# A change to a kernel

A Trainium2 kernel in raw Bass. Each change is traced through the code before it is run; then its result is given, and at the end why.

## The inputs

From the reference program:

~~~python
D_MODEL = 2048
BATCH = 1
SEQ = 256
DEPTH = 2
N_MIXERS = 2
PLE_DIM = 256
CONV_K = 31
FFN_CONV_K = 3
D_FF = 5632
DIFF_HEAD_DIM = 128
DIFF_HEADS = D_MODEL // (2 * DIFF_HEAD_DIM)
Q_BLOCK = 128
N_CONV_LAYERS = (DEPTH + 1) // 2
N_ATTN_LAYERS = DEPTH // 2
RMS_EPS = 1e-6
LN_EPS = 1e-5
MASK_VALUE = -1e30
kernel_name = "hybrid_conformer_conv_diff_attn_convffn"
_drawn_inputs = setup_inputs
def setup_inputs(seed: int = 0) -> dict:
    key = jax.random.key(seed)
    ks = jax.random.split(key, 32)
    D, F, dh = D_MODEL, D_FF, DIFF_HEAD_DIM
    na, nb = N_CONV_LAYERS, N_ATTN_LAYERS
    nrm = lambda k, shape, s: jax.random.normal(k, shape, jnp.float32) * s
    gain = lambda k, shape: 1.0 + 0.05 * jax.random.normal(k, shape, jnp.float32)
    return {
        "x": nrm(ks[0], (BATCH, SEQ, D), 1.0),
        "p": nrm(ks[1], (DEPTH, BATCH, SEQ, PLE_DIM), 1.0),
        "pre_mix_g": gain(ks[2], (DEPTH, D)),
        "post_mix_g": gain(ks[3], (DEPTH, D)),
        "conv_w_pw1": nrm(ks[4], (na, D, 2 * D), D ** -0.5),
        "conv_b_pw1": nrm(ks[5], (na, 2 * D), 0.02),
        "conv_w_dw": nrm(ks[6], (na, CONV_K, D), CONV_K ** -0.5),
        "conv_b_dw": nrm(ks[7], (na, D), 0.02),
        "conv_ln_g": gain(ks[8], (na, D)),
        "conv_ln_b": nrm(ks[9], (na, D), 0.02),
        "conv_w_pw2": nrm(ks[10], (na, D, D), D ** -0.5),
        "conv_b_pw2": nrm(ks[11], (na, D), 0.02),
        "attn_w_qkv": nrm(ks[12], (nb, D, 3 * D), D ** -0.5),
        "attn_lambda_q1": nrm(ks[13], (nb, dh), 0.1),
        "attn_lambda_k1": nrm(ks[14], (nb, dh), 0.1),
        "attn_lambda_q2": nrm(ks[15], (nb, dh), 0.1),
        "attn_lambda_k2": nrm(ks[16], (nb, dh), 0.1),
        "attn_subln_g": gain(ks[17], (nb, 2 * dh)),
        "attn_w_o": nrm(ks[18], (nb, D, D), D ** -0.5),
        "pre_ffn_g": gain(ks[19], (DEPTH, D)),
        "post_ffn_g": gain(ks[20], (DEPTH, D)),
        "ffn_w_in": nrm(ks[21], (DEPTH, D, 2 * F), D ** -0.5),
        "ffn_w_dw": nrm(ks[22], (DEPTH, FFN_CONV_K, 2 * F), FFN_CONV_K ** -0.5),
        "ffn_w_out": nrm(ks[23], (DEPTH, F, D), F ** -0.5),
        "ple_pre_g": gain(ks[24], (DEPTH, D)),
        "ple_w_gate": nrm(ks[25], (DEPTH, D, D), D ** -0.5),
        "ple_b_gate": nrm(ks[26], (DEPTH, D), 0.02),
        "ple_w_proj": nrm(ks[27], (DEPTH, PLE_DIM, D), PLE_DIM ** -0.5),
        "ple_post_g": gain(ks[28], (DEPTH, D)),
    }
def setup_inputs(seed=0):
    import zlib
    import numpy as np
    out = dict(_drawn_inputs(seed))
    spreads = {}
    factors = {'attn_lambda_q1': 64.0,
     'attn_lambda_k1': 54.752,
     'attn_subln_g': 2.691,
     'ple_pre_g': 4.48,
     'ple_b_gate': 24.143,
     'attn_lambda_q2': 6.281,
     'attn_lambda_k2': 6.853}
    for name, (base, spread) in spreads.items():
        noise = np.random.default_rng([zlib.crc32(name.encode()), seed]).standard_normal(out[name].shape)
        drawn = base * np.exp(spread * noise) if base else spread * noise
        out[name] = __import__('jax').numpy.asarray(drawn.astype(out[name].dtype))
    for name, factor in factors.items():
        out[name] = (out[name] * factor).astype(out[name].dtype)
    return out
~~~

## The kernel

This version passes the check below. Parts that the changes do not touch are left out, as marked.

~~~python
import math
from contextlib import ExitStack
import concourse.bass as bass
from concourse import mybir
F32 = mybir.dt.float32
F32R = mybir.dt.float32r
ALU = mybir.AluOpType
ACT = mybir.ActivationFunctionType
AX_X = mybir.AxisListType.X
P = 128
RING = 4
UNIT_KT = 2
UNIT_N = 512
PAIR_N = UNIT_N // 2
# ... lines 15 to 17 left out
class Tally:
    def __init__(self, sem):
        self.sem, self.n, self.loop = sem, 0, None
    def mark(self, ins):
        ins.then_inc(self.sem, 1)
        self.n += 1
    def value(self):
        return self.n if self.loop is None else self.loop[0] * self.loop[1] + self.n
    def enter(self, i, per):
        self.loop = (i, per, self.n)
    def leave(self, count):
        _, per, start = self.loop
        assert self.n - start == per, (self.n - start, per)
        self.n, self.loop = start + per * count, None
def plus(i, per, k):
    return k if i is None else i * per + k
def trunk(nc, t, out):
    D = t["x"].shape[2]
    T = t["x"].shape[1]
    FF = t["ffn_w_out"].shape[1]
    DEPTH = t["p"].shape[0]
    PLE = t["p"].shape[3]
    CK = t["conv_w_dw"].shape[1]
    FK = t["ffn_w_dw"].shape[1]
    DH = t["attn_lambda_q1"].shape[1]
    HEADS = D // (2 * DH)
    KT = D // P
    FT = FF // P
    HALVES = T // P
    NC = D // UNIT_N
    UPC = KT // UNIT_KT
    FUPC = FT // UNIT_KT
    PIECES = NC * HALVES
    assert (DH, HALVES, FK, PLE, UPC, FUPC, DEPTH) == (P, 2, 3, 2 * P, 8, 22, 2)
    LAMBDA_INIT = 0.8 - 0.6 * math.exp(-0.3 * 1)
    SCALE = DH ** -0.5
    CH_GLU, CH_FFN, CH_QK = D // PAIR_N, FF // PAIR_N, D // PAIR_N
    ACT_PAIRS = 5
    PE_TAPS = 17
    GRING = 12
    PAIRS = 2 * CH_GLU
    SUMMED = PAIRS - 3
# ... lines 60 to 68 stand in the diff
    made_before, chunks = {}, 0
    for name in place:
        stage = name.rstrip("01")
        if name == "pw2" or stage in ("down", "gate", "proj", "gates", "v", "wo"):
            made_before[name] = chunks
            chunks += {"gate": 1, "gates": NC - 1}.get(stage, NC)
    sets_before = {"up0": 0, "qk": CH_FFN, "up1": CH_FFN + CH_QK}
    ADD = {"mix0": 0, "ffn0": 1, "ple0": 2, "mix1": 3, "ffn1": 4, "ple1": 5}
    LEFT = {"ln": 0, "ffn0": 1, "ple0": 2, "mix1": 3, "attn": 4, "ffn1": 5, "ple1": 6}
    HNORM = {"mix0": 0, "ffn0": 1, "ple0": 2, "mix1": 3, "ffn1": 4, "ple1": 5}
# ... lines 79 to 88 left out
    nbytes = lambda shape: 4 * math.prod(shape[1:])
# ... lines 90 to 94 left out
    x_at = top[0]
# ... lines 96 to 100 left out
    ident = sb("ident", [P, P])
    ones = sb("ones", [P, P])
    p_rows = sb("p_rows", [P, HALVES, PLE])
    p_x = sb("p_x", [P, PLE // P, 2, T], F32R)
    stat = sb("stat", [P, HALVES, NC])
    hstat = sb("hstat", [P, HALVES, NC])
# ... lines 107 to 129 left out
    for layer in range(DEPTH):
# ... lines 131 to 140 left out
    def tenant(at, name, shape, dt=F32):
        assert at % 32 == 0
        return nc.alloc_sbuf_tensor_at(name, shape, dt, offset=at)
# ... lines 144 to 147 left out
    gain = tenant(work, "gain", [P, D])
# ... lines 149 to 156 left out
    vq = tenant(arena + 5 * SLOT, "vq", [P, KT, 2, T])
    wconv = tenant(arena + 13 * SLOT, "wconv", [P, n_of["conv"]])
    diag = tenant(arena + 13 * SLOT + SLOT // 2, "diag", [P, 2, P])
    products = tenant(arena + 16 * SLOT, "products", [P, ACT_PAIRS - 1, 2, T])
    glu = tenant(arena + 18 * SLOT, "glu", [P, 4, T])
    glu_gate = tenant(arena + 19 * SLOT, "glu_gate", [P, 2, T])
    nshift = tenant(arena + 19 * SLOT + SLOT // 2, "nshift", [P, T])
    inv_d = tenant(arena + 19 * SLOT + 3 * SLOT // 4, "inv_d", [P, P])
# ... lines 165 to 170 stand in the diff
    wg = tenant(raw_at, "wg", [P, GRING, UNIT_KT, UNIT_N])
    z = tenant(arena, "z", [P, HALVES, D])
    sig = tenant(arena + 9 * SLOT, "sig", [P, HALVES, UNIT_N])
    bias = tenant(arena + 14 * SLOT, "bias", [P, D])
    qk = tenant(arena, "qk", [P, HEADS, 4, T])
    v_sb = tenant(arena + 8 * SLOT, "v_sb", [P, HALVES, D])
    w_t = tenant(arena + 12 * SLOT, "w_t", [P, HEADS, 3, P])
    lam_rows = tenant(arena + 12 * SLOT, "lam_rows", [P, 4, P])
# ... lines 179 to 183 left out
    with ctx:
        def sem(name):
            return ctx.enter_context(nc.semaphore(name))
        ps = ctx.enter_context(nc.psum_tensor("ps", [P, 8, UNIT_N], F32))
        tiles = ps[:].rearrange("p b (k t) -> p (b k) t", t=T)
# ... lines 189 to 194 left out
        consts_landed = {name: sem(f"consts_landed_{name}") for name in ("first", "second", "pool")}
# ... lines 196 to 204 left out
        hstats_done = sem("hstats_done")
        var_ready = sem("var_ready")
        rstd_ready = sem("rstd_ready")
        hn_ready = sem("hn_ready")
        turned = sem("turned")
        x_hi = sem("x_hi")
# ... lines 211 to 246 left out
        first_tap = sem("first_tap")
        taps_done = sem("taps_done")
        silu_done = sem("silu_done")
        prod_done = sem("prod_done")
        mid_hi = sem("mid_hi")
# ... lines 252 to 257 stand in the diff
        scores_ready = sem("scores_ready")
        max_ready = sem("max_ready")
        exp_done = sem("exp_done")
        wts_ready = sem("wts_ready")
        wts_turned = sem("wts_turned")
        w_t_ready = sem("w_t_ready")
        pv_done = sem("pv_done")
        o_copied = sem("o_copied")
        ostats_done = sem("ostats_done")
        lam_sums = sem("lam_sums")
# ... lines 268 to 273 stand in the diff
            return u + 1
        def is_split(u):
            return u + RING + 1
        def raw_free(u):
            return u + 1
        def piece(n):
            c, half = divmod(n, HALVES)
            return c, half, slice(UNIT_N * c, UNIT_N * (c + 1))
# ... lines 282 to 310 left out
        def _(sp):
# ... lines 312 to 333 left out
            def projection(layer):
                wv = t["ple_w_proj"][layer].rearrange("(k p) n -> p k n", p=P)
                for c in range(NC):
                    u = place[f"proj{layer}"] + c
                    load(None, 0, u, [(raw[:, u % RING, q], wv[:, q, UNIT_N * c:UNIT_N * (c + 1)])
                                      for q in range(UNIT_KT)])
# ... lines 340 to 361 left out
            with sp.Fori(0, NC - 1) as i:
                for n in range(UPC):
                    u = UPC + n
                    load(i, UPC, u, [(raw[:, u % RING, q], wv[:, UNIT_KT * n + q, bass.ds(i * UNIT_N + UNIT_N, UNIT_N)])
                                     for q in range(UNIT_KT)])
            for layer in range(DEPTH):
                if layer == 1:
                    feature_stage("qk", t["attn_w_qkv"][0], 3, CH_QK)
                    token_stage("v", t["attn_w_qkv"][0, :, 2 * D:3 * D], UPC)
# ... lines 371 to 381 stand in the diff
                c, half, columns = piece(n)
                sp.wait_ge(h_updated, PIECES * ADD["ple1"] + n + 1)
                sp.dma_start(rows[:, half, columns], h[:, half, columns]).then_inc(out_stored, 16)
            sp.wait_ge(out_stored, 16 * PIECES)
        @block.gpsimd
        def _(pool):
            nc.gpsimd.memset(ident[:], 0.0).then_inc(pool_consts, 1)
# ... lines 389 to 394 left out
            nc.gpsimd.memset(inv_d[:], 1.0 / D).then_inc(pool_consts, 1)
# ... lines 396 to 399 left out
            def power(dst, src, n):
                powers[0] += 1
                pool.wait_ge(var_ready, powers[0])
                nc.gpsimd.tensor_tensor(dst, src, minus_half[:, 0:n], ALU.pow).then_inc(rstd_ready, 1)
            def load_gain(src):
                pool.dma_start(gain[:], src.partition_broadcast(P)).then_inc(gain_landed, 16)
# ... lines 406 to 416 left out
            for layer in range(DEPTH):
                if layer == 1:
# ... lines 419 to 421 left out
                    pool.wait_ge(h_updated, PIECES * (ADD["ple0"] + 1))
# ... lines 423 to 432 left out
                pool.wait_ge(mid_ready, CH_FFN * (layer + 1) + 1)
                load_gain(t["post_ffn_g"][layer])
                power(rstd[:], meansq[:], HALVES)
                pool.wait_ge(h_updated, PIECES * (ADD[f"ffn{layer}"] + 1))
# ... lines 437 to 444 left out
        def _(act):
# ... lines 446 to 448 left out
            act.sem_inc(hstats_done, 1)
            def split(i, per, first, n):
                for u in range(first, first + n):
                    act.wait_ge(landed[u % RING], plus(i, 32 * per // RING, 32 * (u // RING + 1)))
                    act.wait_ge(units_used, plus(i, per, slot_free(u)))
                    nc.scalar.copy(w_hi[:, u % RING], raw[:, u % RING]).then_inc(hi_split, 1)
            def chunk(i, per, first, post, tail=0, done=0):
                n = UPC - max(tail, 1)
                split(i, per, first + RING + done, n - done)
                post()
                split(i, per, first + RING + n, UPC - tail - n)
            def col(name, k=0):
                return cols[:, bass.ds(k + col_at[name], 1)]
            def h_squares(norm, add=None, pieces=range(PIECES)):
                for n in pieces:
                    c, half, columns = piece(n)
                    if add is None:
                        act.wait_ge(x_landed[c], 16)
                    else:
                        act.wait_ge(h_updated, PIECES * ADD[add] + n + 1)
                    act.wait_ge(hstats_done, PIECES * HNORM[norm] + n + 1)
                    nc.scalar.activation(h_sink[:], h[:, half, columns], ACT.Square,
                                         accum_out=hstat[:, half, c:c + 1]).then_inc(hstats_done, 1)
            def x_high(left, scale, kts=range(KT)):
# ... lines 473 to 479 stand in the diff
                    act.wait_ge(stats_done, k + (half + 1))
                    nc.scalar.activation(y_sink[:], source(half), ACT.Square,
                                         accum_out=stat[:, half, bass.ds(c, 1)]).then_inc(stats_done, 1)
            def new_h(add, left, scale, first):
                x_high(left, scale, range(KT // 2))
                h_squares(left, add, range(PIECES // 2))
                x_high(left, scale, range(KT // 2, KT))
                split(None, 0, first + RING, 2)
                h_squares(left, add, range(PIECES // 2, PIECES))
                split(None, 0, first + RING + 2, 2)
# ... lines 490 to 506 left out
            def gate_of(p):
# ... lines 508 to 515 left out
                nc.scalar.activation(glu_gate[:, q], source, ACT.Sigmoid, bias=col("conv_b_pw1", KT + p)).then_inc(gates_ready, 1)
# ... lines 517 to 539 left out
            for p in range(PAIRS):
                gate_of(p)
                first_taps(p)
                if p == 2:
                    square(0)
                    square(1)
                    for n in range(PE_TAPS):
                        nc.scalar.activation(tap_diag[:, n], ident[:], ACT.Copy,
                                             scale=wconv[:, (CK - PE_TAPS + n) * KT + PAIRS - 1:(CK - PE_TAPS + n) * KT + PAIRS]).then_inc(diags_made, 1)
# ... lines 549 to 560 left out
            for g in range(KT // 2):
                act.wait_ge(scaled, g + 1)
                for kt in range(2 * g, 2 * g + 2):
                    nc.scalar.activation(vq[:, kt, 0], vq[:, kt, 0], ACT.Silu, bias=col("conv_ln_b", kt),
                                         scale=col("conv_ln_g", kt)).then_inc(silu_ln, 1)
                act.wait_ge(silu_ln, 2 * g + 2)
                nc.scalar.copy(x[:, 2 * g:2 * g + 2, 0], vq[:, 2 * g:2 * g + 2, 0]).then_inc(x_hi, 2)
            def token_stage(name, add, biases=False, done=0):
                def post(i, c):
                    end = place[name] + UPC * (c + 1 if i is None else 1 + peeled)
                    def made(half):
                        if biases:
                            act.wait_ge(biased, c * HALVES + (half + 1))
# ... lines 574 to 582 left out
            for layer in range(DEPTH):
# ... lines 584 to 649 left out
                nc.scalar.copy(p_x[:, :, 0], tiles[:, 14:16]).then_inc(p_hi, 1)
                keep_rstd((3, 5)[layer])
                def up_chunk(i, c, s):
# ... lines 653 to 657 left out
                    act.wait_ge(mid_ready, c + (layer * CH_FFN + 1))
# ... lines 659 to 661 left out
                    for f in range(4):
                        ins = nc.scalar.activation(acc[:, f], ext[:, f, 0:T], ACT.Copy,
                                                   scale=col(f"ffn_tap{layer}0", c * 2 + (f if f < 2 else FT + f - 2)))
                    ins.then_inc(first_tap, 1)
                    ahead(1)
                    act.wait_ge(taps_done, c + (layer * CH_FFN + 1))
                    nc.scalar.activation(sil[:], acc[:, 0:2], ACT.Silu).then_inc(silu_done, 1)
                    ahead(2)
                    act.wait_ge(prod_done, c + (layer * CH_FFN + 1))
                    nc.scalar.copy(mid[:, bass.ds(c * 2, 2), 0], prod[:]).then_inc(mid_hi, 1)
# ... lines 672 to 675 left out
                def down_chunk(i, c, cc, last):
                    per, first = 2 * FUPC, place[f"down{layer}"] + FUPC * (c if i is None else cc)
                    split(i, per, first + 2 * RING, FUPC - RING - 1)
                    y_squares(c * HALVES + PIECES * ADD[f"ffn{layer}"], lambda half: ps[:, c * HALVES + half], c,
                              lambda half: wait_chunk(act, f"down{layer}", c, half, plus(i, per, used(first + FUPC))))
                    split(i, per, first + FUPC + RING - 1, 1 if last else 1 + RING)
                with act.Fori(0, NC // 2 - 1) as i:
                    for cc in range(2):
# ... lines 684 to 690 stand in the diff
                        nc.scalar.activation(sig[:, half], sig[:, half], ACT.Sigmoid).then_inc(sig_done, 1)
                def squares(c):
                    y_squares(c * HALVES + PIECES * ADD[f"ple{layer}"],
                              lambda half: z[:, half, bass.ds(c * UNIT_N, UNIT_N)], c,
# ... lines 695 to 714 stand in the diff
                if last:
                    gate(None, NC - 1, tail=RING)
        @block.vector
        def _(dve):
            dve.sem_inc(split_done, RING)
            dve.sem_inc(set_free, 2)
            dve.sem_inc(mid_ready, 1)
            step = Tally(dve_step)
            stats = [0]
            def split(i, per, first, n):
                for u in range(first, first + n):
                    dve.wait_ge(hi_split, plus(i, per, u + 1))
                    dve.wait_ge(units_used, plus(i, per, slot_free(u)))
                    nc.vector.tensor_tensor(w_lo[:, u % RING], raw[:, u % RING], w_hi[:, u % RING].bitcast(F32),
                                            ALU.subtract).then_inc(split_done, 1)
            def chunk(i, first, post, last=False, done=0):
                split(i, UPC, first + RING + done, UPC - 1 - done)
                post()
                if not last:
                    split(i, UPC, first + RING + UPC - 1, 1)
            def col(name, k=0):
                return cols[:, bass.ds(k + col_at[name], 1)]
            def inverse_root(partial, count):
                stats[0] += 1
                step.mark(nc.vector.tensor_reduce(ssum[:], partial[:], AX_X, ALU.add))
                dve.wait_ge(dve_step, step.value())
                nc.vector.tensor_scalar(meansq[:], ssum[:], 1.0 / count, RMS_EPS, ALU.mult, ALU.add).then_inc(var_ready, 1)
            def x_low(left, scale, kts=range(KT)):
# ... lines 743 to 757 stand in the diff
                    nc.vector.scalar_tensor_tensor(h[:, half, columns], source(c, half), rstd[:, half:half + 1],
                                                   h[:, half, columns], ALU.mult, ALU.add).then_inc(h_updated, 1)
            def new_h(source, left, scale, first):
                dve.wait_ge(dve_step, step.value())
                dve.wait_ge(rstd_ready, stats[0])
                residual(source, range(PIECES // 2))
                x_low(left, scale, range(KT // 2))
                split(None, 0, first + RING - 1, 1)
                residual(source, range(PIECES // 2, PIECES))
                x_low(left, scale, range(KT // 2, KT))
                split(None, 0, first + RING, 2)
                dve.wait_ge(hstats_done, PIECES * (HNORM[left] + 1) + 1)
                inverse_root(hstat, D)
                split(None, 0, first + RING + 2, 2)
                dve.wait_ge(rstd_ready, stats[0])
            def diagonals(source):
                for half in range(HALVES):
                    nc.vector.tensor_scalar(diag[:, half], ident[:], source(half), None, ALU.mult).then_inc(diag_ready, 1)
# ... lines 776 to 778 left out
            def add_bias(c, made, product, dst, scale=None):
                for half in range(HALVES):
                    made(half)
                    rows = bias[:, bass.ds(c * UNIT_N, UNIT_N)]
                    if scale is None:
                        ins = nc.vector.tensor_tensor(dst(half), product(half), rows, ALU.add)
                    else:
                        ins = nc.vector.scalar_tensor_tensor(dst(half), product(half), scale(half), rows, ALU.mult, ALU.add)
                    ins.then_inc(biased, 1)
            def banks(c, half):
# ... lines 789 to 791 left out
            for kt in range(KT):
                if kt % 2 == 0:
                    dve.wait_ge(x_turned, kt // 2 + 1)
                nc.vector.tensor_scalar(x32[:, kt], tiles[:, KT // 2 + kt % (KT // 2)], col("pre_mix_g", kt), None,
                                        ALU.mult).then_inc(x32_ready, 1)
            dve.wait_ge(hstats_done, PIECES * (HNORM["mix0"] + 1) + 1)
            inverse_root(hstat, D)
            dve.wait_ge(rstd_ready, stats[0])
# ... lines 800 to 802 left out
            def unscaled(p):
                wait_pair(dve, p)
                for f in (p, 2 + p):
                    ins = nc.vector.tensor_tensor(glu[:, f], ps[:, f, 0:T], rstd_all[:], ALU.mult)
                ins.then_inc(glu_scaled, 1)
            unscaled(0)
            for g in range(KT // 2):
                two = slice(2 * g, 2 * g + 2)
                nc.vector.tensor_tensor(xn[:, two], x32[:, two], rstd_tiles[:, 0:2], ALU.mult).then_inc(xn_ready, 2)
            dve.wait_ge(cols_ready, len(groups))
            nc.vector.tensor_scalar(lam[:, 6:8], cols[:, col_at["attn_subln_g"]:col_at["attn_subln_g"] + 2],
                                    1.0 - LAMBDA_INIT, None, ALU.mult).then_inc(pads_clear, 1)
            def gated(p):
# ... lines 816 to 818 left out
                nc.vector.scalar_tensor_tensor(u_ext[:, p, PAD:], a, col("conv_b_pw1", p), glu_gate[:, q],
                                               ALU.add, ALU.mult).then_inc(glu_done, 1)
            def convolve(p, taps):
# ... lines 822 to 826 left out
                for n, tap in enumerate(taps):
                    a = n % 2
                    if made[a] is not None:
                        dve.wait_ge(dve_step, made[a])
# ... lines 831 to 835 left out
                    if (n + 1) % each == 0 and 1 <= k < ACT_PAIRS - 1:
# ... lines 837 to 839 left out
                        nc.vector.tensor_tensor(sums, sums, products[:, k], ALU.add).then_inc(products_added, 1)
                dve.wait_ge(dve_step, step.value())
                dve.wait_ge(products_added, (ACT_PAIRS - 1) * p + ACT_PAIRS - 2)
            def join(p):
                both = acc2[:, p % 2]
                nc.vector.tensor_tensor(both, both, products[:, 0], ALU.add).then_inc(products_added, 1)
                dve.wait_ge(products_added, (ACT_PAIRS - 1) * (p + 1))
                if p == PAIRS - 1:
                    dve.wait_ge(pe_taps, 1)
                    step.mark(nc.vector.tensor_tensor(both[:, 0], ps[:, 6, 0:T], both[:, 0], ALU.add))
                    dve.wait_ge(dve_step, step.value())
                nc.vector.tensor_tensor(vq[:, p, 0], both[:, 0], both[:, 1], ALU.add).then_inc(v_done, 1)
            def add_up(p):
                if 1 <= p < SUMMED:
# ... lines 854 to 856 left out
                    nc.vector.tensor_tensor(vq_sum[:], vq[:, p], vq[:, 0] if p == 1 else vq_sum[:], ALU.add).then_inc(v_summed, 1)
            for p in range(PAIRS):
# ... lines 859 to 863 left out
                if p == 2:
                    dve.wait_ge(shift_ready, 1)
                    dve.wait_ge(v_done, 2)
                    nc.vector.tensor_tensor(vq[:, 0:2, 0], vq[:, 0:2, 0], nshift[:].unsqueeze(1).to_broadcast([P, 2, T]),
                                            ALU.add).then_inc(v_shifted, 1)
# ... lines 869 to 876 left out
            scale = ps[:, 7, 0:T].unsqueeze(1).to_broadcast([P, 2, T])
            def center(groups_of_two):
                for g in groups_of_two:
                    part = vq[:, 2 * g:2 * g + 2, 0]
                    nc.vector.tensor_tensor(part, part, mean, ALU.subtract).then_inc(centered, 1)
            def scale_up(g):
                dve.wait_ge(centered, g + 1)
                part = vq[:, 2 * g:2 * g + 2, 0]
                nc.vector.tensor_tensor(part, part, scale, ALU.mult).then_inc(scaled, 1)
            def low_of(g):
                tiles_of = slice(2 * g, 2 * g + 2)
                dve.wait_ge(x_hi, KT * LEFT["ln"] + 2 * (g + 1))
# ... lines 889 to 895 left out
            dve.wait_ge(dve_step, step.value())
            step.mark(nc.vector.tensor_tensor(ssum[:], ssum[:], ssum[:], ALU.mult))
            dve.wait_ge(dve_step, step.value())
            nc.vector.scalar_tensor_tensor(meansq[:], ps[:, 3:5, 0:1].rearrange("p a b -> p (a b)"), LN_EPS, ssum[:],
                                           ALU.add, ALU.subtract).then_inc(var_ready, 1)
# ... lines 901 to 946 left out
            for layer in range(DEPTH):
                if layer == 1:
                    new_h(z_pieces, "mix1", lambda kt: col("pre_mix_g", KT + kt), place["qk"])
                    rstd_diagonals()
                    def qk_chunk(i, c, s, last):
# ... lines 952 to 957 left out
                        dve.wait_ge(dve_step, step.value())
                        nc.vector.tensor_tensor(qk[:, c], qk[:, c], rstd_tiles, ALU.mult).then_inc(set_free, 1)
# ... lines 960 to 968 left out
                    for k in range(2):
                        nc.vector.tensor_tensor_reduce(lam_rows[:, 2 * k], lam_rows[:, 2 * k], lam_rows[:, 2 * k + 1], 1.0, 0.0,
                                                       ALU.mult, ALU.add, lam[:, k:k + 1]).then_inc(lam_sums, 1)
# ... lines 972 to 974 left out
                    dve.wait_ge(dve_step, step.value())
                    step.mark(nc.vector.tensor_scalar(lam[:, 5:6], lam[:, 4:5], -LAMBDA_INIT, None, ALU.add))
                    qk_chunk(None, CH_QK - 1, 1, True)
                    def maxima(a):
# ... lines 979 to 984 left out
                        dve.wait_ge(dve_step, step.value())
                        step.mark(nc.vector.tensor_reduce(nmax[:, b], score[:, b, :, 0:n], AX_X, ALU.max))
                        dve.wait_ge(dve_step, step.value())
                        nc.vector.tensor_scalar(nmax[:, b], nmax[:, b], -1.0, None, ALU.mult).then_inc(max_ready, 1)
                    def weights(a):
# ... lines 990 to 992 left out
                        dve.wait_ge(dve_step, step.value())
# ... lines 994 to 997 left out
                        dve.wait_ge(dve_step, step.value())
                        nc.vector.scalar_tensor_tensor(wts[:, b, 0:n], probs[:, 1, 0:n], coef[:, b, 1:2], wts[:, b, 0:n],
                                                       ALU.mult, ALU.add).then_inc(wts_ready, 1)
# ... lines 1001 to 1005 left out
                    def head_means(c):
# ... lines 1007 to 1009 left out
                        nc.vector.tensor_scalar(omean[:, mine], ostat[:, mine], 1.0 / (2 * DH), RMS_EPS, ALU.mult, ALU.add).then_inc(var_ready, 1)
                    def head_norm(c):
                        dve.wait_ge(rstd_ready, stats[0])
                        dve.wait_ge(o_copied, BPC * (c + 1))
                        for half in range(HALVES):
                            part = hn[:, half, UNIT_N * c:UNIT_N * (c + 1)].rearrange("p (a e) -> p a e", e=2 * DH)
                            nc.vector.tensor_tensor(part, part, orstd[:, 2 * c:2 * c + 2, half].unsqueeze(2).to_broadcast([P, 2, 2 * DH]),
                                                    ALU.mult).then_inc(hn_ready, 1)
# ... lines 1018 to 1051 left out
                def up_chunk(i, c, s):
# ... lines 1053 to 1056 left out
                    def taps(tap):
                        for f in range(4):
                            ins = nc.vector.scalar_tensor_tensor(
# ... lines 1060 to 1065 left out
                    part = ext[:, :, FK - 1:]
                    step.mark(nc.vector.tensor_tensor(part, ps[:, 4 * s:4 * s + 4, 0:T], part, ALU.add))
                    dve.wait_ge(dve_step, step.value())
                    nc.vector.tensor_tensor(part, part, rstd_tiles, ALU.mult).then_inc(set_free, 1)
# ... lines 1070 to 1072 left out
                    dve.wait_ge(dve_step, step.value())
# ... lines 1074 to 1076 left out
                    nc.vector.tensor_tensor(prod[:], sil[:], acc[:, 2:4], ALU.mult).then_inc(prod_done, 1)
# ... lines 1078 to 1082 left out
                dve.wait_ge(rstd_all_ready, (2, 4)[layer])
                with dve.Fori(0, CH_FFN // 2) as i:
                    step.enter(i, 4)
                    for s in range(2):
                        up_chunk(i, i * 2 + s, s)
                    step.leave(CH_FFN // 2)
# ... lines 1089 to 1106 stand in the diff
                            wait_chunk(dve, f"gate{layer}", 0, half, used(place[f"gate{layer}"] + UPC))
                        else:
                            end = place[f"gates{layer}"] + UPC * (c if i is None else 1)
                            wait_chunk(dve, f"gates{layer}", c - 1, half, plus(i, UPC, used(end)))
                    if i is not None or c:
# ... lines 1112 to 1118 stand in the diff
                        nc.vector.tensor_tensor(part, part, sig[:, half], ALU.mult).then_inc(z_done, 1)
                    times_gain(c * HALVES + PIECES * ADD[f"ple{layer}"], c,
                               lambda half: z[:, half, bass.ds(c * UNIT_N, UNIT_N)], i is None and c == NC - 1)
# ... lines 1122 to 1130 stand in the diff
                    step.leave(NC - 2)
                if not last:
                    chunk(None, place[f"gates{layer}"] + UPC * (NC - 2), lambda: gate_post(None, NC - 1), True)
                else:
                    split(None, 0, place[f"gates{layer}"] + UPC * (NC - 2) + RING, UPC - RING)
                    gate_post(None, NC - 1)
                    dve.wait_ge(dve_step, step.value())
                    dve.wait_ge(rstd_ready, stats[0])
                    residual(z_pieces, range(PIECES))
        @block.tensor
        def _(pe):
            pe.sem_inc(units_used, RING)
            mm = nc.tensor.matmul
            def turn(n_before, chunks):
                for c in chunks:
                    pe.wait_ge(hn_ready, n_before + HALVES * (c + 1))
                    for half in range(HALVES):
                        for kt in range(4 * c, 4 * c + 4):
# ... lines 1149 to 1154 stand in the diff
                        kt += 4 * c
                        if n == 0:
# ... lines 1157 to 1163 stand in the diff
                for half in range(HALVES):
                    ins = mm(ps[:, bank, P * half:P * (half + 1)], ones[:], diag[:, half], start=True, stop=True)
                ins.then_inc(spread, 1)
            def feature_chunk(i, per, name, s, c, left, n, between=None):
                def product(j, blocks):
                    u = place[name] + n * UPC + j
# ... lines 1170 to 1181 left out
                if i is None and n == 0:
                    early = 2
                    pe.wait_ge(x_ready, KT * LEFT[left] + 4)
                    for j in range(early):
                        product(j, (0, 1))
                for j in range(UPC):
                    if i is None and n == 0:
                        pe.wait_ge(x_ready, KT * LEFT[left] + max(2 * j + 2, KT // 2))
# ... lines 1190 to 1198 left out
            def token_unit(u, bank, kts, operand, start, stop):
                for half in range(HALVES):
                    for q, kt in enumerate(kts):
                        hi, lo = (operand[:, kt, a, P * half:P * (half + 1)] for a in range(2))
                        first, last = start and q == 0, stop and q == UNIT_KT - 1
                        mm(bank(half), hi, w_hi[:, u % RING, q], start=first, stop=False)
                        mm(bank(half), hi, w_lo[:, u % RING, q], start=False, stop=False)
                        ins = mm(bank(half), lo, w_hi[:, u % RING, q], start=False, stop=last)
                    if stop and half == 0:
                        ins.then_inc(half_made, 1)
                ins.then_inc(units_used, 1)
            def token_chunk(i, first, bank, left=None, between=lambda j: None, start_with=4):
                for j in range(UPC):
                    u = first + j
                    if left is not None:
                        pe.wait_ge(x_ready, KT * LEFT[left] + max(2 * j + 2, start_with))
                    pe.wait_ge(split_done, plus(i, UPC, is_split(u)))
                    token_unit(u, bank, (2 * j, 2 * j + 1), x, j == 0, j == UPC - 1)
                    between(j)
# ... lines 1218 to 1317 left out
            for layer in range(DEPTH):
# ... lines 1319 to 1403 left out
                feature_stage(f"up{layer}", f"ffn{layer}", CH_FFN, embedding_rows)
                with pe.Fori(0, NC // 2) as i:
                    for cc in range(2):
                        for j in range(FUPC):
                            u = place[f"down{layer}"] + cc * FUPC + j
                            if cc == 0:
# ... lines 1410 to 1425 stand in the diff
        "conv_ln_b", "conv_w_pw2", "conv_b_pw2", "attn_w_qkv", "attn_lambda_q1", "attn_lambda_k1",
        "attn_lambda_q2", "attn_lambda_k2", "attn_subln_g", "attn_w_o", "pre_ffn_g", "post_ffn_g", "ffn_w_in",
        "ffn_w_dw", "ffn_w_out", "ple_pre_g", "ple_w_gate", "ple_b_gate", "ple_w_proj", "ple_post_g"]
def kernel(**inputs):
    import numpy as np
# ... lines 1431 to 1442 left out
~~~

## The check

Each version is built for the chip and then run in the instruction-level simulator with its race detector on. The run must end, and the outputs must be finite and agree with the reference within bounds. A version can fail by a data race, a semaphore race, a deadlock, NaN or inf, wrong values, a read of memory that it has not written, or a refusal by the build. The simulator fills memory that was never written with NaN and refuses most reads of bytes that still belong to an earlier tile.

## Change 1, to the kernel above

~~~diff
--- before.py
+++ after.py
@@ -60,9 +60,9 @@
     SLOT_OF = (6, 10, 7, 11, 0, 4, 8, 1, 2, 3, 5, 9)
     place, UNITS = {}, 0
     for name, units in (("pw2", NC * UPC),
-                        ("up0", CH_FFN * UPC), ("down0", NC * FUPC), ("gate0", UPC), ("proj0", NC), ("gates0", (NC - 1) * UPC),
+                        ("up0", CH_FFN * UPC), ("down0", NC * FUPC), ("proj0", NC), ("gate0", UPC), ("gates0", (NC - 1) * UPC),
                         ("qk", CH_QK * UPC), ("v", NC * UPC), ("wo", NC * UPC),
-                        ("up1", CH_FFN * UPC), ("down1", NC * FUPC), ("gate1", UPC), ("proj1", NC), ("gates1", (NC - 1) * UPC)):
+                        ("up1", CH_FFN * UPC), ("down1", NC * FUPC), ("proj1", NC), ("gate1", UPC), ("gates1", (NC - 1) * UPC)):
         place[name] = UNITS
         UNITS += units
         assert units % RING == 0
@@ -165,6 +165,7 @@
     inv_p = tenant(arena + 19 * SLOT + 7 * SLOT // 8, "inv_p", [P, P])
     acc2 = tenant(arena + 20 * SLOT + SLOT // 2, "acc2", [P, 2, 2, T])
     vq_sum = tenant(arena + 21 * SLOT + SLOT // 2, "vq_sum", [P, 2, T])
+    y_kept = tenant(x_at + nbytes([P, KT, T]), "y_kept", [P, PIECES, UNIT_N])
     x32 = tenant(x_at, "x32", [P, KT, T])
     xn = tenant(x_at + nbytes([P, KT, T]), "xn", [P, KT, T])
     tap_diag = tenant(x_at, "tap_diag", [P, PE_TAPS, P])
@@ -252,6 +253,7 @@
         mid_ready = sem("mid_ready")
         biased = sem("biased")
         proj_ready = sem("proj_ready")
+        y_moved = sem("y_moved")
         sig_done = sem("sig_done")
         z_done = sem("z_done")
         v_ready = sem("v_ready")
@@ -268,6 +270,8 @@
         lam_exps = sem("lam_exps")
         dve_step = sem("dve_step")
         out_stored = sem("out_stored")
+        def turned_at(left, kt):
+            return (12, 0, 12, 4)[kt // 4] + kt % 4 if left in ("ple0", "ple1") else kt
         def used(u):
             return u + RING
         def slot_free(u):
@@ -371,11 +375,11 @@
                     token_stage("wo", t["attn_w_o"][0], UPC)
                 feature_stage(f"up{layer}", t["ffn_w_in"][layer], 2, CH_FFN)
                 token_stage(f"down{layer}", t["ffn_w_out"][layer], FUPC, 2)
+                projection(layer)
                 wv = t["ple_w_gate"][layer].rearrange("(k p) n -> p k n", p=P)
                 for j in range(UPC):
                     u = place[f"gate{layer}"] + j
                     load(None, 0, u, [(raw[:, u % RING, q], wv[:, UNIT_KT * j + q, 0:UNIT_N]) for q in range(UNIT_KT)])
-                projection(layer)
                 token_stage(f"gates{layer}", t["ple_w_gate"][layer][:, UNIT_N:], UPC)
             rows = out[0].rearrange("(h p) n -> p h n", p=P)
             for n in range(PIECES):
@@ -473,7 +477,7 @@
                 for kt in kts:
                     if kt % 4 == 0:
                         act.wait_ge(turned, PIECES * (LEFT[left] - 1) + kt // 2 + 2)
-                    nc.scalar.activation(x[:, kt, 0], tiles[:, kt], ACT.Copy, scale=scale(kt)).then_inc(x_hi, 1)
+                    nc.scalar.activation(x[:, kt, 0], tiles[:, turned_at(left, kt)], ACT.Copy, scale=scale(kt)).then_inc(x_hi, 1)
             def y_squares(k, source, c, made):
                 for half in range(HALVES):
                     made(half)
@@ -684,7 +688,6 @@
                         down_chunk(i, i * 2 + cc, cc, False)
                 down_chunk(None, NC - 2, 0, False)
                 down_chunk(None, NC - 1, 1, True)
-                new_h(f"ffn{layer}", f"ple{layer}", lambda kt: col("ple_pre_g", layer * KT + kt), place[f"gate{layer}"])
                 def sigmoid(c):
                     for half in range(HALVES):
                         act.wait_ge(biased, c * HALVES + (HALVES * NC * (layer + 1) + half + 1))
@@ -695,20 +698,34 @@
                               lambda half: act.wait_ge(z_done, c * HALVES + (PIECES * layer + half + 1)))
                 def project(c):
                     act.wait_ge(units_used, used(place[f"proj{layer}"] + c + 1))
-                    b = (2 * c + 2) % (2 * NC)
+                    b = 2 + 2 * (c % 2)
                     nc.scalar.copy(z[:, :, UNIT_N * c:UNIT_N * (c + 1)], ps[:, b:b + 2]).then_inc(proj_ready, 1)
+                gain_of = lambda kt: col("ple_pre_g", layer * KT + kt)
+                first = place[f"gate{layer}"]
+                split(None, 0, first, 1)
+                project(0)
+                split(None, 0, first + 1, 1)
+                x_high(f"ple{layer}", gain_of, range(0, 4))
+                project(1)
+                x_high(f"ple{layer}", gain_of, range(4, 8))
+                h_squares(f"ple{layer}", f"ffn{layer}", range(0, 4))
+                split(None, 0, first + 2, 1)
+                project(2)
+                split(None, 0, first + 3, 1)
+                project(3)
+                x_high(f"ple{layer}", gain_of, range(8, KT))
+                split(None, 0, first + RING, 2)
+                h_squares(f"ple{layer}", f"ffn{layer}", range(4, PIECES))
+                split(None, 0, first + RING + 2, 2)
                 def gate(i, c, tail=0):
                     def post():
                         sigmoid(c)
                         squares(c)
                     chunk(i, UPC, place[f"gates{layer}"] + (0 if i is not None else UPC * (c - 1)), post, tail)
-                split(None, 0, place[f"gate{layer}"] + 2 * RING, RING)
-                sigmoid(0)
-                for c in range(NC):
-                    project(c)
-                    split(None, 0, place[f"gate{layer}"] + 3 * RING + c, 1)
-                    if c == 0:
-                        squares(0)
+                def first_post():
+                    sigmoid(0)
+                    squares(0)
+                chunk(None, 0, first, first_post, done=RING)
                 last = layer + 1 == DEPTH
                 with act.Fori(0, NC - 1 - last) as i:
                     gate(i, i + 1)
@@ -743,15 +760,18 @@
                 for kt in kts:
                     if kt % 2 == 0:
                         dve.wait_ge(x_hi, KT * LEFT[left] + kt + 2)
-                    nc.vector.scalar_tensor_tensor(x[:, kt, 1], tiles[:, kt], scale(kt), x[:, kt, 0].bitcast(F32),
+                    nc.vector.scalar_tensor_tensor(x[:, kt, 1], tiles[:, turned_at(left, kt)], scale(kt), x[:, kt, 0].bitcast(F32),
                                                    ALU.mult, ALU.subtract).then_inc(x_ready, 1)
-            def times_gain(k, c, piece_of, last=False):
+            def times_gain(k, c, piece_of, last=False, kept=None):
                 for half in range(HALVES):
                     dve.wait_ge(stats_done, k + (half + 2))
                     if last and half == HALVES - 1:
                         inverse_root(stat, D)
                     part = piece_of(half)
-                    step.mark(nc.vector.tensor_tensor(part, part, gain[:, bass.ds(c * UNIT_N, UNIT_N)], ALU.mult))
+                    if kept is None:
+                        step.mark(nc.vector.tensor_tensor(part, part, gain[:, bass.ds(c * UNIT_N, UNIT_N)], ALU.mult))
+                    else:
+                        nc.vector.tensor_tensor(kept(half), part, gain[:, bass.ds(c * UNIT_N, UNIT_N)], ALU.mult).then_inc(y_moved, 1)
             def residual(source, pieces):
                 for n in pieces:
                     c, half, columns = piece(n)
@@ -1089,18 +1109,35 @@
                 def down_chunk(i, c, cc, last):
                     per, first = 2 * FUPC, place[f"down{layer}"] + FUPC * (c if i is None else cc)
                     split(i, per, first + 2 * RING, FUPC - RING - 1)
-                    times_gain(c * HALVES + PIECES * ADD[f"ffn{layer}"], c, lambda half: ps[:, c * HALVES + half], last)
+                    times_gain(c * HALVES + PIECES * ADD[f"ffn{layer}"], c, lambda half: ps[:, c * HALVES + half], last,
+                               lambda half: y_kept[:, bass.ds(c * HALVES + half, 1)].rearrange("p a n -> p (a n)"))
                     if not last:
                         split(i, per, first + FUPC + RING - 1, 1 + RING)
                 dve.wait_ge(gain_landed, 16 * (ADD[f"ffn{layer}"] + 1))
                 with dve.Fori(0, NC // 2 - 1) as i:
-                    step.enter(i, 2 * HALVES)
                     for cc in range(2):
                         down_chunk(i, i * 2 + cc, cc, False)
-                    step.leave(NC // 2 - 1)
                 down_chunk(None, NC - 2, 0, False)
                 down_chunk(None, NC - 1, 1, True)
-                new_h(banks, f"ple{layer}", lambda kt: col("ple_pre_g", layer * KT + kt), place[f"gate{layer}"])
+                left, first = f"ple{layer}", place[f"gate{layer}"]
+                gain_of = lambda kt: col("ple_pre_g", layer * KT + kt)
+                kept = lambda c, half: y_kept[:, c * HALVES + half]
+                dve.wait_ge(dve_step, step.value())
+                dve.wait_ge(y_moved, PIECES * (layer + 1))
+                dve.wait_ge(rstd_ready, stats[0])
+                residual(kept, range(PIECES // 2))
+                split(None, 0, first - 1, 2)
+                x_low(left, gain_of, range(0, 4))
+                split(None, 0, first + 1, 1)
+                x_low(left, gain_of, range(4, 8))
+                residual(kept, range(PIECES // 2, PIECES))
+                split(None, 0, first + 2, 2)
+                x_low(left, gain_of, range(8, KT))
+                split(None, 0, first + RING, 2)
+                dve.wait_ge(hstats_done, PIECES * (HNORM[left] + 1) + 1)
+                inverse_root(hstat, D)
+                split(None, 0, first + RING + 2, 2)
+                dve.wait_ge(rstd_ready, stats[0])
                 def gate_post(i, c):
                     def made(half):
                         if i is None and not c:
@@ -1112,7 +1149,7 @@
                         dve.wait_ge(z_done, c * HALVES + PIECES * layer)
                     add_bias(c, made, lambda half: ps[:, c * HALVES + half], lambda half: sig[:, half],
                              lambda half: rstd[:, half:half + 1])
-                    dve.wait_ge(proj_ready, NC * layer + (NC if i is not None or c else 1))
+                    dve.wait_ge(proj_ready, NC * (layer + 1))
                     for half in range(HALVES):
                         dve.wait_ge(sig_done, c * HALVES + (PIECES * layer + half + 1))
                         part = z[:, half, bass.ds(c * UNIT_N, UNIT_N)]
@@ -1122,9 +1159,7 @@
                 last = layer + 1 == DEPTH
                 dve.wait_ge(bias_landed, 16 * (layer + 2))
                 dve.wait_ge(gain_landed, 16 * (ADD[f"ple{layer}"] + 1))
-                split(None, 0, place[f"gate{layer}"] + 2 * RING, RING)
-                gate_post(None, 0)
-                split(None, 0, place[f"gate{layer}"] + 3 * RING, RING)
+                chunk(None, first, lambda: gate_post(None, 0), done=RING)
                 with dve.Fori(0, NC - 2) as i:
                     step.enter(i, HALVES)
                     chunk(i, place[f"gates{layer}"], lambda: gate_post(i, i + 1))
@@ -1149,6 +1184,7 @@
                             ins = nc.tensor.transpose(tiles[:, kt, P * half:P * (half + 1)], hn[:, half, P * kt:P * (kt + 1)], ident[:])
                     ins.then_inc(turned, HALVES)
             def turn_h(add, chunks):
+                left = {"ffn0": "ple0", "ffn1": "ple1"}.get(add)
                 for c in chunks:
                     for n in range(4 * HALVES):
                         half, kt = (0, n) if n < 4 else (1, n - 4)
@@ -1157,7 +1193,7 @@
                             pe.wait_ge(h_updated, PIECES * ADD[add] + HALVES * c + 1)
                         if n == 2:
                             pe.wait_ge(h_updated, PIECES * ADD[add] + HALVES * (c + 1))
-                        ins = nc.tensor.transpose(tiles[:, kt, P * half:P * (half + 1)], h[:, half, P * kt:P * (kt + 1)], ident[:])
+                        ins = nc.tensor.transpose(tiles[:, turned_at(left, kt), P * half:P * (half + 1)], h[:, half, P * kt:P * (kt + 1)], ident[:])
                     ins.then_inc(turned, HALVES)
             def spread_statistic(bank, n):
                 pe.wait_ge(diag_ready, 2 * n)
@@ -1410,16 +1446,25 @@
                                 pe.wait_ge(mid_ready, CH_FFN * layer + j + 2)
                             pe.wait_ge(split_done, i * (2 * FUPC) + is_split(u))
                             token_unit(u, lambda half: ps[:, i * 4 + (2 * cc + half)], (2 * j, 2 * j + 1), mid, j == 0, j == FUPC - 1)
-                turn_h(f"ffn{layer}", range(NC // 2))
-                token_chunk(None, place[f"gate{layer}"], lambda half: ps[:, half], f"ple{layer}",
-                            lambda j: turn_h(f"ffn{layer}", range(NC // 2, NC)) if j == 1 else None)
-                for c in range(NC):
+                def project(c):
                     u = place[f"proj{layer}"] + c
                     pe.wait_ge(split_done, is_split(u))
-                    if c == NC - 1:
-                        pe.wait_ge(biased, HALVES * NC * (layer + 1) + HALVES)
-                    token_unit(u, lambda half: ps[:, (2 * c + 2) % (2 * NC) + half], (0, 1), p_x, True, True)
-                pe.wait_ge(proj_ready, NC * layer + NC - 1)
+                    if c < 2:
+                        pe.wait_ge(y_moved, PIECES * layer + 2 * c + 4)
+                    else:
+                        pe.wait_ge(proj_ready, NC * layer + c - 1)
+                    token_unit(u, lambda half: ps[:, 2 + 2 * (c % 2) + half], (0, 1), p_x, True, True)
+                project(0)
+                project(1)
+                turn_h(f"ffn{layer}", range(NC // 2))
+                project(2)
+                project(3)
+                def rest_of_h(j):
+                    if j == 0:
+                        pe.wait_ge(proj_ready, NC * layer + 3)
+                        turn_h(f"ffn{layer}", range(NC // 2, NC))
+                token_chunk(None, place[f"gate{layer}"], lambda half: ps[:, half], f"ple{layer}", rest_of_h, start_with=KT // 2)
+                pe.wait_ge(proj_ready, NC * (layer + 1))
                 with pe.Fori(0, NC - 1) as i:
                     token_chunk(i, place[f"gates{layer}"], lambda half: ps[:, (i + 1) * HALVES + half])
 _INS = ["x", "p", "pre_mix_g", "post_mix_g", "conv_w_pw1", "conv_b_pw1", "conv_w_dw", "conv_b_dw", "conv_ln_g",
~~~

### Trace

1. The hunks, in order.
- `place`: proj now comes before gate. This touches unit numbers and `made_before`.
- `y_kept`: [P, 8, 512] fp32 over the second half of `x`.
- `y_moved`, a new semaphore; `turned_at`, a tile map for `ple0`/`ple1`.
- SP: `projection(layer)` before the gate loads.
- ACT: `x_high` reads mapped tiles; `new_h` for ple is replaced by an interleaving; `project` uses banks 2-5; the first gate goes through `chunk(done=RING)`.
- DVE: `x_low` mapped; `times_gain` may write `y_kept`; `step.enter/leave` go; `new_h` is inlined; the `proj_ready` wait becomes NC*(layer+1); the first gate goes through `chunk`.
- PE: `turn_h` mapped; projections 0,1 first, then turns of chunks 0,1, projections 2,3, and gate with the other turns.

2. Unit order. Let G = place of gate, so proj is G-4..G-1. ACT's last `down_chunk` has first = G-26: it splits G-18..G-2, then `first + FUPC + RING - 1` = G-1, one unit. The new lines give G, G+1, G+2, G+3, then G+4,5, then G+6,7. `chunk(None, 0, first, first_post, done=RING)` has n=7 and gives G+8..10, then G+11. The gates loop starts at G+8+RING = G+12. No gap, no repeat.

3. DVE units. The last `down_chunk` stops at G-2. `split(None, 0, first - 1, 2)` gives G-1 and G, then G+1; G+2,3; G+4,5; G+6,7. `chunk(..., done=RING)` gives G+8..10 and G+11. This is the same sequence, and SP loads in the same order. `made_before` walks `place`, so `half_made` counts four proj chunks before gate, as PE now issues them (`token_unit` with `stop` increments once each).

4. Removed `step.enter`: does anything in that loop still mark? With `kept` given, the product increments `y_moved`; `inverse_root` marks only when `last`, outside the loop. So Tally stays right, and `y_moved` rises by 8 per layer.

5. Banks of the projections. `project(0)` on PE writes banks 2,3 after `y_moved` >= 8*layer+4: pieces 0-3 have left banks 0-3. `project(1)` writes banks 4,5 after +6. ACT's squares on those banks precede, since `times_gain` waits `stats_done`. `project(2)` reuses 2,3 after `proj_ready` +1, `project(3)` reuses 4,5 after +2; ACT's `b = 2 + 2 * (c % 2)` agrees, and its `units_used` wait of `used(proj + c + 1)` means unit c has finished.

6. Banks of the turns. kt 0-3 go to tiles 12-15 (banks 6,7), kt 4-7 to tiles 0-3 (banks 0,1), kt 8-11 to 12-15 again, kt 12-15 to 4-7 (banks 2,3). The first turns wait `h_updated`, and DVE's residual follows `dve.wait_ge(y_moved, PIECES * (layer + 1))`, so every down bank is evacuated. Is the second use of banks 6,7 safe? `rest_of_h` runs after product j=0, which waited `x_ready` >= base + max(2, 8): all of kt 0-7 was read by DVE, and ACT's read precedes through `x_hi`. The same wait frees banks 0,1 for the gate product. Banks 2,3 need the copy of proj 2: `proj_ready` +3 is waited.

7. ACT against DVE in one bank: `x_low` waits `x_hi` for the pair kt, kt+1. The map keeps pairs in one bank (12,13 in bank 6; 14,15 in bank 7), so DVE reads a bank ACT has left. PSUM must be kept apart by bank and quadrant, reads against reads included, as the Trainium skill's PSUM page says; pair waits do that here.

8. Gates: chunk 1 writes banks 2,3, chunk 2 banks 4,5, chunk 3 banks 6,7. PE waits `proj_ready` NC*(layer+1), and gate's j=7 waited `x_ready` +16, so all turned tiles are read. The dropped `biased` wait guarded proj 3 in banks 0,1; no projection goes there now.

9. `y_kept` against `x`. One kt of `x` is 2*256*4 = 2048 bytes; one piece is 512*4 = 2048 bytes. So piece m lies under kt 8+m. Is a piece overwritten before residual reads it? ACT's kt 8 waits `turned` for chunk 2, whose turn waited `h_updated` for pieces 0-5; kt 8-11 overwrite pieces 0-3. kt 12 waits chunk 3, hence pieces 0-7; kt 12-15 overwrite pieces 4-7. kt 0-7 lie below `y_kept`. Every byte is read first.

10. Is `x` still being read when `y_kept` is first written? Down reads `mid`. The write waits `stats_done`, from ACT after the down chunk was made; the PE page states matmuls complete in program order, so the up products on `x` are over. `y_kept` is read only after all eight `y_moved`.

11. `z` is now written earlier. It sits at the arena base, where `mid` plausibly lies (its tenant line is left out). ACT's copy waits for proj 0's completion, after all down matmuls. `h_sink` is left out too; in `new_h(z_pieces, "mix1")` squares already run beside reads of `z`, so an overlap is unlikely.

12. Cycle of waits, run by hand.
- PE proj 0,1 need splits done inside the last `down_chunk` and `y_moved`; DVE's `split` there precedes `times_gain`.
- ACT splits G after proj 0, copies it, splits G+1 after proj 1. DVE has done residual 0-3 and splits G-1 and G.
- PE turns chunks 0,1; ACT `x_high` 0-3, copy 1, `x_high` 4-7; DVE `x_low` 0-3, split G+1, `x_low` 4-7, residual 4-7.
- PE proj 2 needs copy 0; proj 3 needs copy 1 and split G-1, done. ACT splits G+2, G+3 and copies.
- PE gate j=0, then turns 2,3 with `h_updated` complete. ACT `x_high` 8-15; DVE splits G+2,3 and `x_low` 8-15.
- G+4,5 need gate units 0,1; PE j=1 needs only `x_ready` +8 and the split of G+1. `h_squares` 4-7 follows on ACT, then DVE's `hstats_done` wait is met.
Nothing closes a cycle.

13. First gate post: G+8..10 need G+4..6 used, already split. `proj_ready` complete before. `rstd` is waited with `stats[0]` just before; the pool writes it only after `h_updated` of all pieces.

14. Operands. `y_kept[:, bass.ds(...)].rearrange("p a n -> p (a n)")` merges a size-1 dim; VectorE reads one PSUM tensor and one SBUF tensor and writes fp32 SBUF. The residual has two SBUF tensors, both at partition 0. `turned_at(None, kt)` for other turns gives kt, matching `x_high` for `mix1`. `p_x` comes from before the up stage; its low part was written by DVE before later splits that PE waits on.

15. Weighing. No fault was found. The riskiest access is ACT's `x_high` of kt 8-15 over `y_kept`, closed by `act.wait_ge(turned, PIECES * (LEFT[left] - 1) + kt // 2 + 2)` behind the `h_updated` waits in `turn_h`. What remains is the left-out placement of tenants and pool waits. The forecast is that the version passes.

Verdict before the run: it passes the check (chance of passing: 85 in 100).

### Result

The version passed the check. It also gave the right result on a Trainium2 chip.

## Why change 1 passed

A near version deadlocked:

~~~text
DeadlockException: Deadlock detected!
simulate(): machine quiescent with 34 timeline(s) still parked — deadlock:
  core 0 I-14784: parked on SemWait { wait: SyncWait { sync_type: semaphore, id: 106, ant_name: Some("split_done"), wait_mode: sem_ge_reg, wait_value: None, wait_reg: Some("PE_tmp_14781") }, receive_overhead_ns: 29 }
  core 0 I-2477: parked on SemWait { wait: SyncWait { sync_type: semaphore, id: 136, ant_name: Some("h_updated"), wait_mode: sem_ge_imm, wait_value: Some(41), wait_reg: None }, receive_overhead_ns: 0 }
[cut]
~~~

From that version to this one:

~~~diff
--- before.py
+++ after.py
@@ -1127,5 +1127,5 @@
                 dve.wait_ge(rstd_ready, stats[0])
                 residual(kept, range(PIECES // 2))
-                split(None, 0, first, 1)
+                split(None, 0, first - 1, 2)
                 x_low(left, gain_of, range(0, 4))
                 split(None, 0, first + 1, 1)
~~~

The place most easily broken is the hand-over of unit G-1 (G = `place` of gate, G-1 the last proj unit). On DVE the last `down_chunk` has first = G-26. It splits G-18 to G-2 and, because of `if not last`, never splits G-1. Only `split(None, 0, first - 1, 2)` fills that gap, with G-1 and G. It stands after residual 0-3 and before `x_low`, so `project(3)` on PE finds its unit.

The near version had `split(None, 0, first, 1)`, which skips G-1 in each layer. `split_done` is only a count, so in layer 0 unit G's increment would satisfy `project(3)`'s wait, G+RING (in layer 1, already one short, G+1's would), while `w_lo` for G-1 was never made. Look-ahead hides the shortage until no later unit exists: after two layers DVE has posted UNITS+RING-2, while the last gates unit needs UNITS+RING.

That fits the message. I-14784 waits on `split_done` through a PE register, likely in the final gates loop. I-2477 waits for `h_updated` 41 = 8*5+1, the first piece of `ple1`, likely the store on SP. The message prints no `split_done` value.

The rule comes from the code: ACT, DVE and PE must walk the same unit sequence, because the semaphores carry counts, not unit names.

The trace in hindsight. The forecast was right. Step 3 decided it: it stops the last `down_chunk` at G-2 and takes G-1 and G from the next split. Step 2 fixes the same sequence on ACT. Step 11 guessed at where `mid` and `h_sink` lie, step 14 took the low half of `p_x` from left-out lines, and step 15 named the tenants and pool waits as open. For these inputs the pass settles those doubts in the simulator's check; the correct chip result is a separate observation. Step 15 ranked the `y_kept` overlay as riskiest; the near version shows the unit count was at least as fragile.

To carry over. When a change reorders ring units or opens up a helper that also split some of them, list on each engine every unit number from the last old chunk to the next loop, and check that units skipped by a `last` flag are made up exactly once.
